# A change to a kernel

A Trainium2 kernel in raw Bass. Each change is traced through the code before it is run; then its result is given, and at the end why.

## The inputs

From the reference program:

~~~python
D_MODEL = 1024
BATCH = 1
SEQ = 512
DEPTH = 2
DEC_BATCH = 8
DEC_SEQ = 1
PAST_LEN = 4096
PAGE_SIZE = 128
N_META = 16
N_MIXERS = 2
N_RET_LAYERS = (DEPTH + 1) // 2
N_CONV_LAYERS = DEPTH // 2
RET_HEADS = 4
RET_DK = D_MODEL // RET_HEADS
RET_DV = 2 * RET_DK
RET_VDIM = RET_HEADS * RET_DV
RET_IN = 2 * D_MODEL + 2 * RET_VDIM
RET_CHUNK = 128
ROPE_BASE = 10000.0
CONV_DIM = D_MODEL
CONV_WIDTH = 3
D_FF = 2816
FFN_CONV_WIDTH = 3
NORM_EPS = 1e-6
GN_EPS = 1e-6
kernel_name = "retnet_shortconv_convffn_decoder_step"
_drawn_inputs = setup_inputs
def setup_inputs(seed: int = 0) -> dict:
    key = jax.random.key(seed)
    ks = jax.random.split(key, 20)
    nrm = jax.random.normal
    f32 = jnp.float32
    return {
        "x_prompt": nrm(ks[0], (BATCH, SEQ, D_MODEL), f32),
        "x_sample": nrm(ks[1], (DEC_BATCH, DEC_SEQ, D_MODEL), f32),
        "state_ret": 0.05 * nrm(ks[2], (N_RET_LAYERS, DEC_BATCH, RET_HEADS, RET_DK, RET_DV), f32),
        "state_conv": nrm(ks[3], (N_CONV_LAYERS, DEC_BATCH, CONV_WIDTH - 1, CONV_DIM), f32),
        "state_ffn": nrm(ks[4], (DEPTH, DEC_BATCH, FFN_CONV_WIDTH - 1, D_FF), f32),
        "meta_tokens": nrm(ks[5], (N_META, D_MODEL), f32),
        "norm_mix": 1.0 + 0.05 * nrm(ks[6], (DEPTH, D_MODEL), f32),
        "norm_ffn": 1.0 + 0.05 * nrm(ks[7], (DEPTH, D_MODEL), f32),
        "norm_final": 1.0 + 0.05 * nrm(ks[8], (D_MODEL,), f32),
        "w_ret_in": nrm(ks[9], (N_RET_LAYERS, D_MODEL, RET_IN), f32) * D_MODEL ** -0.5,
        "w_ret_out": nrm(ks[10], (N_RET_LAYERS, RET_VDIM, D_MODEL), f32) * RET_VDIM ** -0.5,
        "w_sc_in": nrm(ks[11], (N_CONV_LAYERS, D_MODEL, 3 * CONV_DIM), f32) * D_MODEL ** -0.5,
        "w_sc_conv": nrm(ks[12], (N_CONV_LAYERS, CONV_WIDTH, CONV_DIM), f32) * CONV_WIDTH ** -0.5,
        "w_sc_out": nrm(ks[13], (N_CONV_LAYERS, CONV_DIM, D_MODEL), f32) * CONV_DIM ** -0.5,
        "w_ffn_in": nrm(ks[14], (DEPTH, D_MODEL, 2 * D_FF), f32) * D_MODEL ** -0.5,
        "w_ffn_conv": nrm(ks[15], (DEPTH, FFN_CONV_WIDTH, D_FF), f32) * FFN_CONV_WIDTH ** -0.5,
        "b_ffn_conv": 0.02 * nrm(ks[16], (DEPTH, D_FF), f32),
        "w_ffn_out": nrm(ks[17], (DEPTH, D_FF, D_MODEL), f32) * D_FF ** -0.5,
    }
def setup_inputs(seed=0):
    import zlib
    import numpy as np
    out = dict(_drawn_inputs(seed))
    spreads = {}
    factors = {'b_ffn_conv': 3.849}
    for name, (base, spread) in spreads.items():
        noise = np.random.default_rng([zlib.crc32(name.encode()), seed]).standard_normal(out[name].shape)
        drawn = base * np.exp(spread * noise) if base else spread * noise
        out[name] = __import__('jax').numpy.asarray(drawn.astype(out[name].dtype))
    for name, factor in factors.items():
        out[name] = (out[name] * factor).astype(out[name].dtype)
    return out
~~~

## The kernel

This version passes the check below. Parts that the changes do not touch are left out, as marked.

~~~python
from contextlib import ExitStack
import numpy as np
import concourse.bass as bass
from concourse import mybir
F32 = mybir.dt.float32
F32R = mybir.dt.float32r
ACT = mybir.ActivationFunctionType
ALU = mybir.AluOpType
P = 128
D = 1024
KD = D // P
N_META, SEQ, NB = 16, 512, 8
TP = N_META + SEQ
T = TP + NB
HEADS, DK, DV = 4, 256, 512
VDIM = HEADS * DV
DFF = 2816
JF = DFF // P
# ... lines 19 to 24 left out
DEC_Q, DEC_ROW = N_LATE, 2 * N_LATE
DEC_STATE, DEC_TAIL, DEC_MASK = DEC_ROW + 5, DEC_ROW + 6, DEC_ROW + 30
DEC_STACK, DEC_ALL = DEC_MASK + 1, DEC_MASK + 25
TILE = 32
C_RET = 8
N_RET = T - C_RET
X_HALVES = ((0, C_RET + N_RET // 2), (C_RET + N_RET // 2, N_RET // 2))
N_SC = T - 12
UNIT = 1024
NR, NS = 2, 4
U_HEAD = 16
U_FFN_IN = [HEADS * U_HEAD, HEADS * U_HEAD + 44 + 22 + 24 + 8]
U_FFN_OUT = [u + 44 for u in U_FFN_IN]
U_SC_IN = U_FFN_OUT[0] + 22
# ... lines 39 to 45 stand in the diff
DOWN = PAIR_A + PAIR_B
XW_RET = X_SETUP + 8 * HEADS
XW_FFN = [XW_RET + 8, XW_RET + 24]
XW_SC = XW_RET + 16
N_CONST = 9
STACK_ZERO = N_CONST + 2
QL_ZERO = N_CONST + 3
ONES_SET = N_CONST + 5
Z_AT = (2, 4, 7, 8)
SEED = 3
FIN_A = (0, 256)
FIN_B = (256, 520)
FIN_SQ = (0, 1, 3, 4)
FIN_STAT = (6, 1, 7)
# ... lines 60 to 62 left out
def build(nc, io):
    ctx = ExitStack()
    def sem(name):
        return ctx.enter_context(nc.semaphore(name))
    def sb(name, shape, dt=F32, scope=ctx):
        return scope.enter_context(nc.sbuf_tensor(name, shape, dt))
    with ctx:
        X = sb("x_res", [P, KD, T])
        with ExitStack() as s0:
            YT = sb("y_t", [P, KD, 520], scope=s0)
# ... lines 73 to 80 left out
        CF = sb("ffn_consts", [P, JF, FF_ROWS])
# ... lines 82 to 95 left out
        with ExitStack() as s1:
            SQ = sb("x_squares", [P, KD, T], scope=s1)
        with ExitStack() as s2:
            with ExitStack() as s3:
                VH = sb("v_rows_hi", [P, 4, DV], F32R, scope=s3)
                VL = sb("v_rows_lo", [P, 4, DV], F32R, scope=s3)
            ZRH = sb("ret_z_hi", [P, 4, N_RET], F32R, scope=s2)
            ZRL = sb("ret_z_lo", [P, 4, N_RET], F32R, scope=s2)
            S = sb("states", [P, NB, 2 * DV], scope=s2)
            O = sb("q_k_or_out", [P, 4, T], scope=s2)
            Q, K = O[:, 0:2, :], O[:, 2:4, :]
            with ExitStack() as s6:
                V = sb("v_rows", [P, 5, DV], scope=s6)
                PR = sb("scores", [P, PCOL[4]], scope=s6)
                VS = sb("v_tail_stack", [P, DV], F32R, scope=s6)
            VB = sb("v_bcast", [P, NB, DV], scope=s2)
            KT = sb("k_tail_stack", [P, DK], F32R, scope=s2)
            with ExitStack() as s7:
                KNH = sb("k_rows_hi", [P, 4, DK], F32R, scope=s7)
                KNL = sb("k_rows_lo", [P, 4, DK], F32R, scope=s7)
            G = sb("gate", [P, 4 * N_RET], scope=s2)
            SE = sb("scores_end", [P, 24], scope=s2)
            SS = sb("scores_end_stack", [P, 24], F32R, scope=s2)
            SH = sb("sample_rows_hi", [P, DV], F32R, scope=s2)
            QG = sb("dec_q", [P, 2, NB], scope=s2)
            ONE_OF = sb("sample_ones", [P, 2, TILE], scope=s2)
            KD8 = sb("dec_k", [P, 2, NB], scope=s2)
            DEC = sb("decay", [P, DEC_ALL], scope=s2)
            QL = sb("late_q_decayed", [P, 2, N_LATE + NB], scope=s2)
            COS = sb("cos_r", [P, T], scope=s2)
# ... lines 126 to 131 stand in the diff
        with ExitStack() as s5:
            YN = sb("y_rows", [P, 4, D], scope=s5)
            YS = sb("y_samples", [P, KD, NB], scope=s5)
        const_in, ffn_in, tab_in = sem("const_in"), sem("ffn_in"), sem("tab_in")
        x_in = [sem(f"x_in{k}") for k in range(KD)]
        raw_in = [sem(f"raw_in{r}") for r in range(NR)]
        dec_in = sem("dec_in")
        s_in = [sem(f"s_in{b}") for b in range(NB)]
        s_out = [sem(f"s_out{b}") for b in range(NB)]
        v_sent, kv_sent, copied, sent = (
            sem("v_sent"), sem("kv_sent"), sem("copied"), sem("sent"))
        vb_in = [sem(f"vb_in{half}") for half in range(2)]
        head_stored, rows_seen = sem("head_stored"), sem("rows_seen")
        const_ready = sem("const_ready")
        unit_done = sem("unit_done")
        mix_in = sem("mix_in")
        part_in = [sem(f"first_part_in{n}") for n in range(2)]
# ... lines 149 to 174 left out
        g_rs, g_lin, z_mul, z_lo = sem("g_rs"), sem("g_lin"), sem("z_mul"), sem("ret_z_lo_ready")
# ... lines 176 to 178 left out
        ys_out, ys_sent = sem("ys_out"), sem("ys_sent")
# ... lines 180 to 199 left out
        w_all = io["w_units"]
        block = ctx.enter_context(nc.Block())
        @block.gpsimd
        def _(pool):
# ... lines 204 to 208 left out
            pool.memset(HL[:, KD * T:].bitcast(F32), 0.0).then_inc(const_ready, 1)
            pool.memset(HT[:], 0.0).then_inc(const_ready, 1)
            pool.memset(TMP[:, 3, 0:NB], 0.0).then_inc(const_ready, 1)
            pool.wait_ge(const_ready, 1)
            pool.affine_select(out=IDENT[:], in_=IDENT[:], compare_op=ALU.not_equal, fill=1.0, base=0,
                               pattern=[[-1, P]], channel_multiplier=1).then_inc(const_ready, 1)
            pool.memset(SEEDT[:, 0:1], 0.0).then_inc(unit_done, NS)
            pool.memset(SEEDT[:, 1:2], 0.0).then_inc(hi_ready, NR)
            pool.memset(SEEDT[:, 2:3], 0.0).then_inc(lo_ready, NR)
            pool.memset(SEEDT[:, 3:4], 0.0).then_inc(up_read, SEED)
            pool.memset(SEEDT[:, 4:5], 0.0).then_inc(sc_read, SEED)
            pool.memset(ONE_OF[:], 0.0).then_inc(const_ready, 1)
            pool.memset(KT[:].bitcast(F32), 0.0).then_inc(const_ready, 1)
            pool.memset(QL[:, :, N_LATE:], 0.0).then_inc(const_ready, 1)
# ... lines 223 to 230 stand in the diff
                need = m * i + (c + 1)
                sp.wait_ge(hi_ready, need)
                sp.wait_ge(lo_ready, need)
                if c == U_SC_IN + 4:
                    sp.sem_inc(head_stored, 1)
                src = w_all[bass.ds(m * i + c, 1)].rearrange("o p n -> (o p) n")
                sp.dma_start(RAW[:, c % NR, :], src).then_inc(raw_in[c % NR], 16)
            def in_heads(h, n):
                if 6 <= n <= 9:
                    sp.wait_ge(tail_read, 4 * h + (n - 5))
                load(n, U_HEAD, h)
            def x_tile(k):
                sp.dma_start(X[:, k, :], io["x_all"][:, k, :]).then_inc(x_in[k], 16)
            st_in = io["state_ret"][0].rearrange("b h (i e) v -> b h i (e v)", e=2)
            st_out = io["ret_s"][0].rearrange("b h (i e) v -> b h i (e v)", e=2)
            kv_dst = io["ret_p"][0, 0].rearrange("h (i e) v -> h i (e v)", e=2)
# ... lines 247 to 252 left out
            in_heads(0, 1)
            for k in range(4, KD):
                x_tile(k)
            in_heads(0, 2)
            sp.dma_start(COS[:], io["cos"]).then_inc(tab_in, 16)
            sp.dma_start(SIN[:], io["sin"]).then_inc(tab_in, 16)
            in_heads(0, 3)
            sp.dma_start(CD[:], io["model_consts"]).then_inc(const_in, 16)
            sp.dma_start(CF[:], io["ffn_consts"]).then_inc(ffn_in, 16)
            def ffn_in_unit(l, i, n):
                load(U_FFN_IN[l] + 4 * i + n)
            def next_unit(h, n):
                if h < HEADS - 1:
                    in_heads(h + 1, n)
                else:
                    ffn_in_unit(0, 0, n)
            def store_state(h, b):
                sp.wait_ge(s_upd, NB * h + (b + 1))
                sp.dma_start(st_out[b, h], S[:, b, :]).then_inc(s_out[b], 16)
            def head(h, first, last):
                def load_state(b):
# ... lines 274 to 290 stand in the diff
                sp.wait_ge(v_tail, 4 * h + 4)
                sp.dma_start(VSCR, V[16:24, 4, :]).then_inc(v_sent, 16)
                for n in range(11, 14):
# ... lines 294 to 316 stand in the diff
            for l in range(2):
# ... lines 318 to 329 stand in the diff
                    load(U_FFN_OUT[l] + n)
                    if n == 4:
                        sp.wait_ge(gf_kept, JF * (l + 1))
                        sp.dma_start(io["ffn_last"][l], GF[l][:].rearrange("p t j -> p (t j)")).then_inc(sent, 16)
            ffn_units(0)
            with sp.Fori(0, 4) as i:
                for n in range(6):
                    load(U_SC_IN + n, 6, i)
            for n in range(8):
                load(U_SC_OUT + n)
            sp.wait_ge(gc_kept, KD)
            sp.dma_start(io["conv_last"], GC[:].rearrange("p t j -> p (t j)")).then_inc(sent, 16)
            ffn_units(1)
            for b in range(4):
                sp.wait_ge(rows_dve, FIN_ROWS[b])
                sp.wait_ge(rows_act, FIN_ROWS[b])
                sp.dma_start(io["y_prompt"][0, P * b:P * (b + 1), :], YN[:, b, :]).then_inc(sent, 16)
            sp.wait_ge(copied, 48)
            sp.wait_ge(sent, 16 * (4 + 2 + 1))
            sp.wait_ge(ys_sent, 16)
        @block.tensor
        def _(pe):
            mm = pe.matmul
            def three(s, w, lhs, xh, xl, first, last):
                wh, wl = lhs
                for n, (a, b) in enumerate(((wh, xh), (wh, xl), (wl, xh))):
                    lo = 0
                    for half, at, n_col in spans(w):
                        out = mm(PS[:, 2 * s + half, at:at + n_col], a, b[:, lo:lo + n_col],
                                 start=first and n == 0, stop=last and n == 2)
# ... lines 360 to 425 left out
            def head(h, first, last):
# ... lines 427 to 440 left out
                def samples(b0):
# ... lines 442 to 448 left out
                for n in range(4, 8):
                    if n > 5:
                        samples(4 * (n - 6))
# ... lines 452 to 571 left out
                for p, kks in ((0, (0, 1)), (1, (0, 1)), (0, (2, 3)), (1, (2, 3)), (2, (0, 1, 2, 3)), (3, (0, 1, 2, 3))):
# ... lines 573 to 579 left out
                    for kk in kks:
                        if p == 0:
                            pe.wait_ge(z_lo, 4 * h + (kk + 1))
# ... lines 583 to 586 left out
            for h in range(HEADS):
                head(h, h == 0, h == HEADS - 1)
            def ffn(l, norm):
# ... lines 590 to 593 left out
                def body(i, first):
                    if first:
                        pe.wait_ge(x_written, x_all - 2)
                        pair_of_k(c0, PAIR_A, u0, w, h_ready=8 * norm, between=lambda: norm_statistic(norm, x_all, n_in))
                        pe.wait_ge(rstd, norm + 1)
                    else:
                        pe.wait_ge(up_read, 2 * i + (JF * l + SEED))
                        pair_of_k(c0, PAIR_A, u0, w, 4, i)
                        pe.wait_ge(gate_read, 2 * i + JF * l)
                    pair_of_k(c0 + 4, PAIR_B, u0 + 2, wo, 4, i)
                body(0, True)
                with pe.Fori(1, JF // 2) as i:
                    body(i, False)
                parts = ((0, 256, 256), (1, 0, 264)) if l == 1 else spans(wo)
                def down(t, c, j, kk, only=None):
                    at = kk * 512 + t * P
                    wh, wl = WH[:, c % NS, at:at + P], WL[:, c % NS, at:at + P]
                    for q, (a, z) in enumerate(((wh, ZH), (wh, ZL), (wl, ZH))):
                        lo = 0
                        for half, to, n_col in parts:
                            if only in (None, half):
                                out = mm(PS[:, 2 * DOWN[t] + half, to:to + n_col], a, z[:, j, lo:lo + n_col],
                                         start=j == 0 and q == 0, stop=j == JF - 1 and q == 2)
                            lo += n_col
                    return out
                for n in range(22 if l == 0 else 20):
# ... lines 620 to 625 left out
                    for kk, t in order:
                        j = 2 * v + kk
                        if g == 0 and t == 0:
                            pe.wait_ge(ff_lo, JF * l + 8 * l + j + 1)
                        if j == 0:
                            if g == 1:
                                pe.wait_ge(x_written, XW_FFN[l] - 8 + t + 1)
                            elif t == 0:
                                pe.wait_ge(up_read, JF * (l + 1) + SEED)
                            elif t >= 2:
                                pe.wait_ge(gate_read, JF * (l + 1) + t - 3)
# ... lines 637 to 642 left out
            def final(down):
# ... lines 644 to 652 left out
                def row_squares(tile, half, first=False, last=False):
                    for b in (2 * half, 2 * half + 1):
                        out = mm(PS[:, FIN_STAT[half], 300 + b:301 + b], TMP[:, tile, b * P:b * P + P], MEAN_D[:, 0:1],
                                 start=first and b == 2 * half, stop=last and b == 2 * half + 1)
                    return out
                def sample_squares(tile, first=False, last=False):
                    return mm(PS[:, FIN_STAT[2], 308:316], MEAN_D[:], TMP[:, tile, SEQ:SEQ + NB], start=first, stop=last)
# ... lines 660 to 665 left out
                for t in finish(1):
                    if t == 0:
# ... lines 668 to 671 left out
                        row_squares(FIN_SQ[3], 0, last=True).then_inc(fin_stat, 1)
# ... lines 673 to 687 left out
                row_squares(FIN_SQ[3], 1, last=True).then_inc(fin_stat, 1)
# ... lines 689 to 698 left out
                sample_squares(FIN_SQ[3], last=True).then_inc(fin_stat, 1)
            ffn(0, 1)
            w = N_SC // 2
            def sc_body(i, first):
                for pair in range(2):
                    for which in range(3):
                        slots = PAIRS[(pair + which) % 2]
                        n = pair * 6 + which * 2
                        if first and n == 0:
                            pe.wait_ge(x_written, XW_FFN[0] - 2)
                            pair_of_k(12, slots, U_SC_IN, w, h_ready=16,
                                      between=lambda: norm_statistic(2, XW_FFN[0], N_SC))
# ... lines 711 to 716 left out
            with pe.Fori(1, 2) as i:
                sc_body(i, False)
            for n in range(8):
# ... lines 720 to 728 left out
                for kk in range(4):
                    k = 4 * half + kk
                    if pair == 0:
                        pe.wait_ge(ff_lo, JF + k + 1)
                    for e in range(2):
                        out = three(slots[e], w, lhs_pair(c, kk, e), ZH[:, k, :], ZL[:, k, :], k == 0, k == KD - 1)
# ... lines 735 to 737 left out
        def _(act):
            fn = act.activation
            act.dma_start(MIX[:], io["mix_gain"].rearrange("p k o -> p (k o)")).then_inc(mix_in, 16)
            def split_hi(c, m=0, i=0):
                act.wait_ge(unit_done, m * i + (c + 1))
                rounds = c // NR + 1
                act.wait_ge(raw_in[c % NR], (16 * m // NR) * i + 16 * rounds)
                fn(WH[:, c % NS, :], RAW[:, c % NR, :], ACT.Copy).then_inc(hi_ready, 1)
# ... lines 746 to 777 left out
            split_hi(1)
# ... lines 779 to 785 left out
            split_hi(2)
            square_x(3)
            square_x(4)
            split_hi(3)
            for k in range(5, KD):
                square_x(k)
            split_hi(NS)
            fn(SEEDT[:, 6:7], EPST[:], ACT.Sqrt).then_inc(warm, 1)
            split_hi(NS + 1)
# ... lines 795 to 798 left out
            def outer(h, b):
                if b == 0:
                    act.wait_ge(z_mul, 8 * h + 8)
                if b in (0, NB // 2):
                    act.wait_ge(vb_in[b // (NB // 2)], 16 * h + 16)
                if b >= 2:
                    act.wait_ge(s_upd, 8 * h + (b - 1))
                for e in range(2):
                    at = (b % 2) * 1024 + e * DV
                    fn(G[:, at:at + DV], VB[:, b, :], ACT.Copy, scale=KD8[:, e, b:b + 1]).then_inc(samp_kv, 1)
            def head(h, first, last):
# ... lines 810 to 816 left out
                if first:
                    split_hi(2 + NS, U_HEAD, h)
                    fold(0)
                else:
                    split_hi(NS, U_HEAD, h)
                    split_hi(1 + NS, U_HEAD, h)
                    fold(0)
                    split_hi(2 + NS, U_HEAD, h)
                split_hi(3 + NS, U_HEAD, h)
                fold(4)
                split_hi(4 + NS, U_HEAD, h)
# ... lines 828 to 841 left out
                    act.wait_ge(prep_step, 12)
                act.wait_ge(knat_done, 2 * h + 1)
                for j in range(4):
                    src = PS[:, (6, 6, 7, 7)[j], (j % 2) * DK:(j % 2 + 1) * DK]
                    fn(KNH[:, j, :], src, ACT.Copy, scale=DEC[:, DEC_ROW + j:DEC_ROW + j + 1]).then_inc(kn_ready, 1)
                act.wait_ge(knat_done, 2 * h + 2)
                act.wait_ge(const_ready, STACK_ZERO)
                for at in (0, 64):
                    fn(KT[at:at + 16, :], PS[0:16, 3, 0:DK], ACT.Copy, scale=DEC[0:16, DEC_ROW + 4:DEC_ROW + 5]).then_inc(kt_hi, 1)
                act.wait_ge(v_tail, 4 * h + 4)
                act.wait_ge(vs_base, h + 1)
                for at in (0, 32):
                    fn(VS[at:at + 24, :], V[0:24, 4, :], ACT.Copy).then_inc(vs_hi, 1)
                act.wait_ge(p_ready, 5 * h + 5)
# ... lines 856 to 865 stand in the diff
                    act.wait_ge(inner_done, 4 * h + (dt + 1))
                    at = 1024 * INNER[dt] + CUT + C_RET
                    fn(O[:, dt, C_RET:], PS[:].rearrange("p b n -> p (b n)")[:, at:at + N_RET], ACT.Copy).then_inc(o_ready, 1)
                split_hi(8 + NS, U_HEAD, h)
                act.wait_ge(kv_sent, 16 * h + 16)
                for dt in range(4):
                    act.wait_ge(o_cent, 4 * h + (dt + 1))
                    fn(TMP[:, dt, 0:N_RET], O[:, dt, C_RET:], ACT.Square).then_inc(o_sq, 1)
                split_hi(9 + NS, U_HEAD, h)
                act.wait_ge(gstat_done, 2 * h + 2)
                root(3, N_RET // 2, halves(TMP[:, 4, 0:N_RET]), g_std)
                def silu(t):
                    act.wait_ge(g_lin, 4 * h + (t + 1))
                    g = G[:, t * N_RET:(t + 1) * N_RET]
                    fn(g, g, ACT.Silu).then_inc(g_silu, 1)
                def z_round(dt):
                    act.wait_ge(z_mul, 8 * h + Z_AT[dt])
                    fn(ZRH[:, dt, :], O[:, dt, C_RET:], ACT.Copy).then_inc(z_hi, 1)
                silu(0)
                silu(1)
                z_round(0)
                z_round(1)
                silu(2)
                silu(3)
                z_round(2)
                z_round(3)
                split_hi(10 + NS, U_HEAD, h)
                split_hi(11 + NS, U_HEAD, h)
# ... lines 894 to 901 stand in the diff
                            norm_tile(k, 1, C_RET, N_RET, D_FFN)
                if last:
                    split_hi(15 + NS, U_HEAD, h)
            for h in range(HEADS):
                head(h, h == 0, h == HEADS - 1)
# ... lines 907 to 920 stand in the diff
                        j = 2 * i + t
                        fn(TMP[:, 2 + t, 0:n_out - NB], TMP[:, t, 2:n_out - 6], ACT.Identity,
                           bias=CF[:, bass.ds(j, 1), FF_BIAS + l], scale=CF[:, bass.ds(j, 1), FF_CONV + 3 * l]).then_inc(conv_some, 1)
                        fn(TMP[:, 2 + t, n_out - NB:n_out], CF[:, bass.ds(j, 1), 16 * l:16 * l + NB].rearrange("p o b -> p (o b)"),
                           ACT.Copy).then_inc(conv_some, 1)
                    split_hi(u0 + 2 + NS, 4, i)
                    for t in range(2):
# ... lines 928 to 942 stand in the diff
                    if m % 11 == 10 and (g is not None or m == 10):
                        for k in range(4 * (m // 11), 4 * (m // 11) + 4):
                            act.wait_ge(x_written, XW_FFN[l] - 8 + k + 1)
                            norm_tile(k, norm_no, c, n, g)
                    c_u = U_FFN_OUT[l] + m + NS
                    if c_u < U_ALL:
                        split_hi(c_u)
            ffn(0, 1)
            down_norm(0, 2, 12, N_SC, D_MIX + 1)
            def sc_body(i, first):
                for pair in range(2):
                    for n in range(4):
                        split_hi(U_SC_IN + NS + 6 * pair + n, 12, i)
                        if first and pair == 0 and n == 0:
                            act.wait_ge(stat_done, 3)
                            root(3, N_SC // 2, halves(R[:, 12:]), rstd)
                    for t in range(2):
                        j = 4 * i + 2 * pair + t
                        act.wait_ge(sc_read, 12 * i + (SEED + 6 * pair + 3 + t))
                        fn(TMP[:, 2 + t, 2:N_SC - NB], TMP[:, t, 0:N_SC - NB - 2], ACT.Copy,
                           scale=CD[:, bass.ds(j, 1), D_CONV]).then_inc(conv_some, 1)
                        fn(TMP[:, 2 + t, N_SC - NB:N_SC], CD[:, bass.ds(j, 1), D_STATE:D_STATE + NB].rearrange("p o b -> p (o b)"),
                           ACT.Copy).then_inc(conv_some, 1)
                    for n in range(4, 6):
                        split_hi(U_SC_IN + NS + 6 * pair + n, 12, i)
                    for t in range(2):
                        act.wait_ge(sc_read, 12 * i + (SEED + 6 * pair + 5 + t))
                        fn(ZH[:, bass.ds(4 * i + 2 * pair + t, 1), :].rearrange("p o n -> p (o n)"), TMP[:, 2 + t, 0:N_SC],
                           ACT.Copy).then_inc(ff_hi, 1)
            sc_body(0, True)
            with act.Fori(1, 2) as i:
                sc_body(i, False)
            for n in range(8):
                split_hi(U_SC_OUT + NS + n)
# ... lines 977 to 1002 left out
            act.wait_ge(fin_rn, 1)
            act.wait_ge(fin_t, 2)
            fin_rows(0, 1, 2)
            for t in range(2, 4):
                fin_square(1, t)
                fin_scale(1, t)
            act.wait_ge(fin_t, 4)
            fin_rows(1, 1, 6)
            act.wait_ge(fin_stat, 2)
            fn(RN[:, 2:4], PS[:, FIN_STAT[1], 302:304], ACT.Sqrt, bias=EPST[:]).then_inc(fin_root, 1)
            act.wait_ge(fin_rn, 2)
            act.wait_ge(fin_t, 6)
            fin_rows(2, 1, 3)
            act.wait_ge(fin_t, 8)
# ... lines 1017 to 1022 stand in the diff
            def split_lo(c, m=0, i=0):
                dve.wait_ge(hi_ready, m * i + (NR + c + 1))
                tt(WL[:, c % NS, :], RAW[:, c % NR, :], WH[:, c % NS, :].bitcast(F32), ALU.subtract).then_inc(lo_ready, 1)
            def norm_tile(k, norm, c, n, g):
                if g is not None:
                    dve.wait_ge(h_hi, 8 * norm + k)
                    stt(h_cols(HL, k, c, n), X[:, k, c:c + n], CD[:, k, g:g + 1], h_cols(HH, k, c, n).bitcast(F32),
                        ALU.mult, ALU.subtract).then_inc(h_lo, 1)
                dve.wait_ge(h_sq, 8 * norm + k + 1)
                if k == 1:
                    tt(TMP[:, 2, 0:n], TMP[:, 0, 0:n], TMP[:, 1, 0:n], ALU.add).then_inc(ss_sum, 1)
                elif k > 1:
                    dve.wait_ge(ss_sum, 7 * norm + k - 1)
                    tt(TMP[:, 2, 0:n], TMP[:, 2, 0:n], TMP[:, k % 2, 0:n], ALU.add).then_inc(ss_sum, 1)
# ... lines 1037 to 1081 left out
            def prepare(dst, s0, s1, w0, w1, bias, n):
# ... lines 1083 to 1085 left out
                c = G[:, JF * NB:(JF + n) * NB].rearrange("p (j b) -> p j b", b=NB)
# ... lines 1087 to 1095 left out
            def prepare_all():
                dve.wait_ge(ffn_in, 16)
                for l in range(2):
                    st = CF[:, :, 16 * l:16 * l + 16].rearrange("p j (b r) -> p j r b", r=2)
                    w0 = FF_CONV + 3 * l
                    prepare(CF[:, :, 16 * l:16 * l + NB], st[:, :, 0, :], st[:, :, 1, :], CF[:, :, w0:w0 + 1],
                            CF[:, :, w0 + 1:w0 + 2], CF[:, :, FF_BIAS + l:FF_BIAS + l + 1], JF)
# ... lines 1103 to 1116 left out
            def update(h, b):
                dve.wait_ge(samp_kv, 16 * h + (2 * b + 2))
                at = (b % 2) * 1024
                stt(S[:, b, :], S[:, b, :], DEC[:, DEC_STATE:DEC_STATE + 1], G[:, at:at + 1024], ALU.mult, ALU.add).then_inc(s_upd, 1)
            def head(h, first, last):
# ... lines 1122 to 1241 left out
                def z_rest(dt):
                    dve.wait_ge(z_hi, 4 * h + (dt + 1))
                    tt(ZRL[:, dt, :], O[:, dt, C_RET:], ZRH[:, dt, :].bitcast(F32), ALU.subtract).then_inc(z_lo, 1)
# ... lines 1245 to 1262 left out
                gate_linear(3)
                z_product(2)
                z_product(3)
                z_rest(2)
                z_rest(3)
                split_lo(NS + 10, U_HEAD, h)
                split_lo(NS + 11, U_HEAD, h)
                for p in range(4):
                    dve.wait_ge(unit_done, U_HEAD * h + (NS + 13 + p))
                    for e in range(2):
                        x = halves(X[:, 2 * p + e, C_RET:])
                        tt(x, x, slot(PAIRS[p % 2][e], N_RET // 2), ALU.add).then_inc(x_written, 1)
                    if not (last and p == 3):
                        split_lo(NS + 12 + p, U_HEAD, h)
# ... lines 1277 to 1284 stand in the diff
                head(h, h == 0, h == HEADS - 1)
# ... lines 1286 to 1304 stand in the diff
                    split_lo(u0 + 1 + NS, 4, i)
                    for t in range(2):
                        j = 2 * i + t
                        dve.wait_ge(up_read, 2 * i + (JF * l + SEED + t + 1))
                        ts(GF[l][:, :, bass.ds(j, 1)].rearrange("p n o -> p (n o)"), TMP[:, t, n_in - 10:n_in], 1.0, None, ALU.mult).then_inc(gf_kept, 1)
                        dve.wait_ge(conv_some, 4 * i + ((2 * JF + 16) * l + 2 * t + 2))
                        stt(TMP[:, 2 + t, 0:n_out - NB], TMP[:, t, 3:n_out - 5], CF[:, bass.ds(j, 1), FF_CONV + 3 * l + 1],
                            TMP[:, 2 + t, 0:n_out - NB], ALU.mult, ALU.add).then_inc(conv_sum, 1)
                    for t in range(2):
                        j = 2 * i + t
                        dve.wait_ge(conv_sum, 4 * i + (2 * JF * l + 2))
                        stt(TMP[:, 2 + t, 0:n_out], TMP[:, t, 4:n_in], CF[:, bass.ds(j, 1), FF_CONV + 3 * l + 2],
                            TMP[:, 2 + t, 0:n_out], ALU.mult, ALU.add).then_inc(conv_sum, 1)
                    split_lo(u0 + 2 + NS, 4, i)
                    dve.wait_ge(conv_sum, 4 * i + (2 * JF * l + 4))
                    dve.wait_ge(unit_done, 4 * i + (u0 + NS + 4))
                    for t in range(2):
                        tt(halves(TMP[:, t, 4:n_in]), slot(PAIR_B[t], n_out // 2), halves(R[:, c0 + 4:]), ALU.mult).then_inc(gate_read, 1)
                    split_lo(u0 + 3 + NS, 4, i)
                    for t in range(2):
                        dve.wait_ge(gate_read, 2 * i + (JF * l + t + 1))
                        dve.wait_ge(ff_silu, 2 * i + (JF * l + t + 1))
                        tt(TMP[:, 2 + t, 0:n_out], TMP[:, 2 + t, 0:n_out], TMP[:, t, 4:n_in], ALU.mult).then_inc(ff_mul, 1)
                    for t in range(2):
                        dve.wait_ge(ff_hi, 2 * i + ((JF + 8) * l + t + 1))
# ... lines 1330 to 1337 stand in the diff
                for m in range(22):
                    c_u = U_FFN_OUT[l] + m + NS
                    if m % 11 == 10 and (g is not None or m == 10):
                        grp = m // 11
                        for t in range(5):
                            if t < 3:
                                dve.wait_ge(down_done, 6 * l + 3 * grp + t + 1)
                            elif t == 3:
                                dve.wait_ge(unit_done, c_u + 1)
                            if t < 4:
                                if l == 0:
                                    x, part = halves(X[:, t + 4 * grp, T - n_out:]), slot(DOWN[t], n_out // 2)
                                else:
                                    x = X[:, t, T - n_out:]
# ... lines 1352 to 1359 left out
            down_norm(0, 2, 12, N_SC, D_MIX + 1)
            R2 = TMP[:, 4, 0:N_SC]
            def sc_body(i, first):
                w = N_SC // 2
                for pair in range(2):
# ... lines 1365 to 1373 left out
                    else:
                        dve.wait_ge(ff_hi, 4 * i + (JF + 2 * pair))
                    dve.wait_ge(unit_done, 12 * i + (U_SC_IN + NS + n0 + 2))
                    for t in range(2):
                        tt(halves(TMP[:, t, 0:N_SC]), slot(PAIRS[pair][t], w), halves(R2), ALU.mult).then_inc(sc_read, 1)
# ... lines 1379 to 1382 left out
                    for t in range(2):
                        u = halves(TMP[:, t, 0:N_SC])
                        tt(u, u, slot(PAIRS[1 - pair][t], w), ALU.mult).then_inc(sc_read, 1)
                    for t in range(2):
                        j = 4 * i + 2 * pair + t
                        dve.wait_ge(sc_read, 12 * i + (SEED + n0 + 3 + t))
                        ts(GC[:, :, bass.ds(j, 1)].rearrange("p n o -> p (n o)"), TMP[:, t, N_SC - 10:N_SC], 1.0, None, ALU.mult).then_inc(gc_kept, 1)
                        dve.wait_ge(conv_some, 8 * i + (2 * JF + 4 * pair + 2 * t + 2))
                        a = TMP[:, 2 + t, 2:N_SC - NB]
                        stt(a, TMP[:, t, 1:N_SC - NB - 1], CD[:, bass.ds(j, 1), D_CONV + 1], a, ALU.mult, ALU.add).then_inc(sc_step, 1)
                    dve.wait_ge(sc_step, 12 * i + (2 + n0 + 2))
                    for t in range(2):
                        j = 4 * i + 2 * pair + t
                        a = TMP[:, 2 + t, 2:N_SC]
                        stt(a, TMP[:, t, 2:N_SC], CD[:, bass.ds(j, 1), D_CONV + 2], a, ALU.mult, ALU.add).then_inc(sc_step, 1)
                    dve.wait_ge(sc_step, 12 * i + (2 + n0 + 4))
                    for t in range(2):
                        a = TMP[:, 2 + t, 0:N_SC]
# ... lines 1401 to 1404 left out
                    for t in range(2):
                        a = halves(TMP[:, 2 + t, 0:N_SC])
                        tt(a, a, slot(PAIRS[pair][t], w), ALU.mult).then_inc(sc_read, 1)
                    split_lo(U_SC_IN + NS + n0 + 5, 12, i)
                    for t in range(2):
                        dve.wait_ge(ff_hi, 4 * i + (JF + 2 * pair + t + 1))
                        z = bass.ds(4 * i + 2 * pair + t, 1)
                        tt(ZL[:, z, :].rearrange("p o n -> p (o n)"), TMP[:, 2 + t, 0:N_SC],
                           ZH[:, z, :].rearrange("p o n -> p (o n)").bitcast(F32), ALU.subtract).then_inc(ff_lo, 1)
            sc_body(0, True)
            with dve.Fori(1, 2) as i:
                sc_body(i, False)
            for n in range(8):
                if n % 2 == 1:
                    dve.wait_ge(unit_done, U_SC_OUT + n + NS + 1)
                    for t in range(2):
                        x = halves(X[:, n - 1 + t, 12:])
                        tt(x, x, slot(PAIRS[(n // 2) % 2][t], N_SC // 2), ALU.add).then_inc(x_written, 1)
# ... lines 1423 to 1475 left out
            tt(YS[:], YT[:, :, SEQ:], R[:, 0:NB].rearrange("p (o b) -> p o b", o=1).broadcast_to(wide), ALU.mult).then_inc(ys_out, 1)
def shape_constants():
# ... lines 1478 to 1482 left out
    lg = np.log(1.0 - 2.0 ** (-5.0 - np.arange(HEADS)))
    p, n = np.arange(P), np.arange(TP)
    decay = np.zeros((HEADS, P, DEC_ALL), np.float32)
    diff = n[None, 0:N_LATE] - p[:, None]
    for h in range(HEADS):
# ... lines 1488 to 1500 left out
def weight_units(w_ret_in, w_ret_out, w_sc_in, w_sc_out, w_ffn_in, w_ffn_out):
# ... lines 1502 to 1506 left out
    for h in range(HEADS):
# ... lines 1508 to 1516 left out
    for l in range(2):
        for i in range(JF // 2):
# ... lines 1519 to 1535 left out
_OUTS = [("y_prompt", (1, SEQ, D)), ("y_sample", (P, KD * NB)), ("ret_p", (1, 1, HEADS, DK, DV)),
         ("ret_s", (1, NB, HEADS, DK, DV)), ("ffn_last", (2, P, 10 * JF)), ("conv_last", (P, 10 * KD)),
         ("ffn_s0", (2, NB, DFF)), ("conv_s0", (NB, D))]
def kernel(**inputs):
# ... lines 1540 to 1542 left out
    arrays, io = {}, {}
# ... lines 1544 to 1552 left out
    given.update(shape_constants())
    for name, a in given.items():
        a = np.ascontiguousarray(a)
        arrays[f"in_{name}_dram"] = a
        io[name] = nc.dram_tensor(f"in_{name}_dram", a.shape, mybir.dt.from_np(a.dtype), kind="ExternalInput").ap()
    for name, shape in _OUTS:
        io[name] = nc.dram_tensor(f"out_{name}_dram", shape, F32, kind="ExternalOutput").ap()
    build(nc, io)
    r = _run(nc, [arrays], core_ids=[0])
    out = {name: np.asarray(r.results[0][f"out_{name}_dram"]) for name, _ in _OUTS}
    ffn = out["ffn_last"].reshape(2, P, 10, JF).transpose(0, 2, 3, 1).reshape(2, 10, DFF)
    conv = out["conv_last"].reshape(P, 10, KD).transpose(1, 2, 0).reshape(10, D)
    y_sample = out["y_sample"].reshape(P, KD, NB).transpose(2, 1, 0).reshape(NB, 1, D)
    return (out["y_prompt"], y_sample, out["ret_p"], out["ret_s"],
            conv[None, None, 0:2], np.stack([out["conv_s0"], conv[2:]], axis=1)[None],
            ffn[:, None, 0:2], np.stack([out["ffn_s0"], ffn[:, 2:]], axis=2))
~~~

## The check

Each version is built for the chip and then run in the instruction-level simulator with its race detector on. The run must end, and the outputs must be finite and agree with the reference within bounds. A version can fail by a data race, a semaphore race, a deadlock, NaN or inf, wrong values, a read of memory that it has not written, or a refusal by the build. The simulator fills memory that was never written with NaN and refuses most reads of bytes that still belong to an earlier tile.

## Change 1, to the kernel above

~~~diff
--- before.py
+++ after.py
@@ -39,7 +39,8 @@
 U_SC_OUT = U_SC_IN + 24
 U_ALL = U_FFN_OUT[1] + 22
 X_SETUP = 0
-UPDATES = (((), (0, 1), (2, 3), (4, 5, 6, 7)), ((0, 1), (2, 3), (), ()))
+UPDATES = ((), (0, 1), (2, 3), (4, 5, 6, 7))
+FFN_UPDATES = ((0, 1, 2, 3), (4, 5, 6, 7))
 PAIR_A, PAIR_B = (1, 2), (0, 3)
 PAIRS = (PAIR_A, PAIR_B)
 INNER = (1, 2, 3, 1)
@@ -126,6 +127,7 @@
             SIN = sb("sin_r", [P, T], scope=s2)
         with ExitStack() as s4:
             ZH = sb("z_hi", [P, JF, N_SC], F32R, scope=s4)
+            sb("z_gap", [P, 888], scope=s4)
             ZL = sb("z_lo", [P, JF, N_SC], F32R, scope=s4)
             GF = [sb(f"ffn_last{l}", [P, 10, JF], scope=s4) for l in range(2)]
             GC = sb("conv_last", [P, 10, KD], scope=s4)
@@ -223,8 +225,6 @@
             pool.wait_ge(const_ready, N_CONST + 1)
             for g in range(2):
                 pool.memset(ONE_OF[:, g, 24 + 4 * g:26 + 4 * g], 1.0).then_inc(const_ready, 1)
-            pool.wait_ge(ys_out, 1)
-            pool.dma_start(io["y_sample"], YS[:].rearrange("p k b -> p (k b)")).then_inc(ys_sent, 16)
         @block.sync
         def _(sp):
             def load(c, m=0, i=0):
@@ -274,17 +274,15 @@
                     if not first:
                         sp.wait_ge(s_out[b], 16 * h)
                     sp.dma_start(S[:, b, :], st_in[b, h]).then_inc(s_in[b], 16)
-                if not first:
-                    for b in range(4):
-                        load_state(b)
-                for n in range(4, 6):
-                    in_heads(h, n)
+                if first:
+                    for n in range(4, 6):
+                        in_heads(h, n)
                 if first:
                     sp.wait_ge(ss_sum, 7)
                 else:
                     sp.wait_ge(s_upd, NB * h)
                 sp.dma_start(DEC[:], io["decay"][h]).then_inc(dec_in, 16)
-                for b in range(0 if first else 4, NB):
+                for b in range(NB):
                     load_state(b)
                 for n in range(6, 11):
                     in_heads(h, n)
@@ -294,23 +292,24 @@
                     in_heads(h, n)
                 sp.wait_ge(kv_ready, h + 1)
                 sp.dma_start(kv_dst[h], KV).then_inc(kv_sent, 16)
+                in_heads(h, 14)
                 sp.wait_ge(v_sent, 16 * h + 16)
                 sp.wait_ge(inner_done, 4 * h + 4)
                 for half in range(2):
                     b = half * NB // 2
                     sp.dma_start(VB[:, b:b + NB // 2, :], VSCR[b:b + NB // 2, :].partition_broadcast(P)).then_inc(vb_in[half], 16)
-                for n in range(14, 16):
-                    in_heads(h, n)
-                for n in range(2):
+                in_heads(h, 15)
+                for n in range(4):
                     next_unit(h, n)
-                for p in range(4):
-                    for b in UPDATES[last][p]:
-                        store_state(h, b)
-                    if p in (1, 2):
-                        next_unit(h, 1 + p)
                 if last:
-                    ffn_in_unit(0, 1, 0)
-                    for b in range(4, NB):
+                    for n in range(2):
+                        ffn_in_unit(0, 1, n)
+                else:
+                    for p in (1, 2):
+                        for b in UPDATES[p]:
+                            store_state(h, b)
+                        next_unit(h, 3 + p)
+                    for b in UPDATES[3]:
                         store_state(h, b)
             for h in range(HEADS):
                 head(h, h == 0, h == HEADS - 1)
@@ -318,12 +317,16 @@
                 sp.dma_start(io["ffn_s0"][l], io["state_ffn"][l, :, 1, :]).then_inc(copied, 16)
             sp.dma_start(io["conv_s0"], io["state_conv"][0, :, 1, :]).then_inc(copied, 16)
             def ffn_units(l):
-                if l == 1:
-                    for n in range(4):
-                        ffn_in_unit(l, 0, n)
-                for n in range(1 if l == 0 else 0, 4):
-                    ffn_in_unit(l, 1, n)
-                with sp.Fori(2, JF // 2) as i:
+                if l == 0:
+                    for i in range(2):
+                        ffn_in_unit(l, i + 1, 2)
+                        for b in FFN_UPDATES[i]:
+                            store_state(HEADS - 1, b)
+                        ffn_in_unit(l, i + 1, 3)
+                        if i == 0:
+                            for n in range(2):
+                                ffn_in_unit(l, 2, n)
+                with sp.Fori(3 if l == 0 else 0, JF // 2) as i:
                     for n in range(4):
                         load(U_FFN_IN[l] + n, 4, i)
                 for n in range(22):
@@ -856,10 +859,10 @@
                 act.wait_ge(ss_set, 1)
                 for at in (0, 64):
                     fn(SS[at:at + 24, :], SE[0:24, :], ACT.Copy).then_inc(ss_hi, 1)
-                split_hi(5 + NS, U_HEAD, h)
                 for e in range(2):
                     act.wait_ge(mid_done, 2 * h + e + 1)
                     fn(KM[:, e * DV:(e + 1) * DV], PS[:, 6 + e, :], ACT.Copy).then_inc(mid_ready, 1)
+                split_hi(5 + NS, U_HEAD, h)
                 split_hi(6 + NS, U_HEAD, h)
                 split_hi(7 + NS, U_HEAD, h)
                 for dt in range(4):
@@ -894,8 +897,9 @@
                 for p in range(4):
                     if not (last and p == 3):
                         split_hi(12 + p + NS, U_HEAD, h)
-                    for b in UPDATES[last][p]:
-                        outer(h, b)
+                    if not last:
+                        for b in UPDATES[p]:
+                            outer(h, b)
                     if last:
                         for k in (2 * p, 2 * p + 1):
                             act.wait_ge(x_written, XW_RET - 8 + k + 1)
@@ -907,14 +911,13 @@
             def ffn(l, norm_no):
                 c0, n_in = (8, 528) if l == 0 else (12, 524)
                 n_out, u0 = n_in - 4, U_FFN_IN[l]
-                def body(i, first):
+                def body(i, first, samples=()):
                     split_hi(u0 + NS, 4, i)
                     if first:
                         act.wait_ge(stat_done, norm_no + 1)
                         root(3, n_in // 2, halves(R[:, c0:]), rstd)
-                    if first and l == 0:
-                        for b in range(4, NB):
-                            outer(HEADS - 1, b)
+                    for b in samples:
+                        outer(HEADS - 1, b)
                     split_hi(u0 + 1 + NS, 4, i)
                     for t in range(2):
                         act.wait_ge(up_read, 2 * i + (JF * l + SEED + t + 1))
@@ -928,15 +931,16 @@
                         act.wait_ge(conv_sum, 4 * i + (2 * JF * l + 3 + t))
                         fn(TMP[:, 2 + t, 0:n_out], TMP[:, 2 + t, 0:n_out], ACT.Silu).then_inc(ff_silu, 1)
                     split_hi(u0 + 3 + NS, 4, i)
-                    if first and l == 0:
-                        for b in range(NB):
-                            act.wait_ge(s_out[b], 16 * HEADS)
                     for t in range(2):
                         act.wait_ge(ff_mul, 2 * i + (JF * l + t + 1))
                         fn(ZH[:, bass.ds(2 * i + t, 1), 0:n_out].rearrange("p o n -> p (o n)"), TMP[:, 2 + t, 0:n_out],
                            ACT.Copy).then_inc(ff_hi, 1)
-                body(0, True)
-                with act.Fori(1, JF // 2) as i:
+                body(0, True, FFN_UPDATES[0] if l == 0 else ())
+                if l == 0:
+                    body(1, False, FFN_UPDATES[1])
+                    for b in range(NB):
+                        act.wait_ge(s_out[b], 16 * HEADS)
+                with act.Fori(2 if l == 0 else 1, JF // 2) as i:
                     body(i, False)
             def down_norm(l, norm_no, c, n, g):
                 for m in range(22):
@@ -1017,6 +1021,8 @@
             fin_rows(3, 1, 5)
             act.wait_ge(fin_stat, 3)
             fn(R[:, 0:NB], PS[:, FIN_STAT[2], 308:316], ACT.Sqrt, bias=EPST[:]).then_inc(fin_root, 1)
+            act.wait_ge(ys_out, 1)
+            act.dma_start(io["y_sample"], YS[:].rearrange("p k b -> p (k b)")).then_inc(ys_sent, 16)
         @block.vector
         def _(dve):
             tt, ts, stt = dve.tensor_tensor, dve.tensor_scalar, dve.scalar_tensor_tensor
@@ -1277,8 +1283,9 @@
                     if last:
                         for k in (2 * p, 2 * p + 1):
                             norm_tile(k, 1, C_RET, N_RET, D_FFN)
-                    for b in UPDATES[last][p]:
-                        update(h, b)
+                    if not last:
+                        for b in UPDATES[p]:
+                            update(h, b)
                 if last:
                     split_lo(NS + 15, U_HEAD, h)
             for h in range(HEADS):
@@ -1286,19 +1293,18 @@
             def ffn(l, norm_no):
                 c0, n_in = (8, 528) if l == 0 else (12, 524)
                 n_out, w, u0 = n_in - 4, n_in // 2, U_FFN_IN[l]
-                def body(i, first):
+                def body(i, first, samples=()):
                     split_lo(u0 + NS, 4, i)
                     if first:
                         dve.wait_ge(rstd, norm_no + 1)
                         dve.reciprocal(R[:, c0:], R[:, c0:]).then_inc(r_ready, 1)
                         dve.wait_ge(r_ready, norm_no + 1)
-                        if l == 0:
-                            for b in range(4, NB):
-                                update(HEADS - 1, b)
                         if l == 1:
                             dve.wait_ge(ff_hi, JF + 8)
                     else:
                         dve.wait_ge(ff_hi, 2 * i + (JF + 8) * l)
+                    for b in samples:
+                        update(HEADS - 1, b)
                     dve.wait_ge(unit_done, 4 * i + (u0 + NS + 2))
                     for t in range(2):
                         tt(halves(TMP[:, t, 0:n_in]), slot(PAIR_A[t], w), halves(R[:, c0:]), ALU.mult).then_inc(up_read, 1)
@@ -1330,8 +1336,10 @@
                         z = bass.ds(2 * i + t, 1)
                         tt(ZL[:, z, 0:n_out].rearrange("p o n -> p (o n)"), TMP[:, 2 + t, 0:n_out],
                            ZH[:, z, 0:n_out].rearrange("p o n -> p (o n)").bitcast(F32), ALU.subtract).then_inc(ff_lo, 1)
-                body(0, True)
-                with dve.Fori(1, JF // 2) as i:
+                body(0, True, FFN_UPDATES[0] if l == 0 else ())
+                if l == 0:
+                    body(1, False, FFN_UPDATES[1])
+                with dve.Fori(2 if l == 0 else 1, JF // 2) as i:
                     body(i, False)
             def down_norm(l, norm_no, c, n, g):
                 n_out = 524 - 4 * l
~~~

### Trace

**1. The hunks, in order.**
- `UPDATES` becomes one tuple; `FFN_UPDATES` is new.
- `z_gap` `[P, 888]` goes between `ZH` and `ZL`, moving `ZL`, `GF`, `GC` up 3552 bytes.
- Pool loses the `y_sample` DMA.
- SP head: units 4 and 5 of a later head load in the previous head; all eight states load after `DEC`.
- SP head: unit 14 goes ahead of the `VB` loads. Units 0 to 3 of the next head precede the stores; the last head stores nothing.
- `ffn_units(0)` stores the last head's states.
- ACT: `split_hi(5 + NS)` follows the `KM` copies.
- ACT and DVE: the last head's `outer`/`update` run in FFN bodies 0 and 1. The `s_out` wait follows body 1; the loops start at 2.
- ACT issues the `y_sample` DMA.

**2. Does the gap put `ZL` clear of `S`?** T = 536, N_RET = 528, N_SC = 524. After `s3` closes, offsets from the scope base are:
- `ZRH` 0 to 8448, `ZRL` to 16896, `S` to 49664 (32768 bytes);
- `O` to 58240, then, `s6` closed, `VB` to 74624, `KT` to 75648;
- `G` to 84096, `SE` and `SS` to 84288, `SH` to 86336, `QG` to 86400, `ONE_OF` to 86656, `KD8` to 86720, then `DEC`.

In `s4`, `ZH` takes 22·524·4 = 46112 and the gap ends at 46112 + 3552 = 49664, exactly the end of `S`. `ZL` runs to 95776. All these sizes are multiples of 32. `ZL` therefore never touches `S`.

**3. Can `ZH` overwrite a state not yet stored?** A column block j is 2096 bytes. Blocks 0 to 7 end at 16768, below 16896. Block 8 is the first on `S`, and body 4 writes it. ACT passes `act.wait_ge(s_out[b], 16 * HEADS)` after body 1, hence before body 2. Blocks 0 to 3, written without that wait, lie on `ZRH`, whose PE reads finished before the output units completed and x was written.

**4. Can `ZL` overwrite inputs of the late updates?** Bodies 0 and 1 write blocks 0 to 3: 49664 to 58048, inside `O` and below `VB` at 58240. Block 4 reaches 60144 and does hit `VB`, but in body 2. By then DVE has passed `dve.wait_ge(samp_kv, 16 * h + (2 * b + 2))` for b = 7, so ACT's reads of `VB` and `KD8` are complete. `G` begins at block 12 and `DEC` near block 17, much later. `O` was last read by `z_round` and `z_rest`, before the FFN.

**5. Does `GF` now land on something live in body 0?** `GF[0]` starts at 95776. `DEC` starts at 86720 with `DEC_ALL` = 2·N_LATE + 55 words; reaching 95776 needs N_LATE above 1100, while `diff` indexes N_LATE out of 528 positions. So `DEC` is not under it. `QL`, `COS` or `SIN` may be, and those belong to the heads, before this point. The scope's overall growth cannot be totalled because N_LATE and lines 73 to 95 are left out; it is at most 3552 bytes.

**6. Non-last head, SP order, h = 0.** A load of c needs both splits of c − 2, from NR = 2. Units 16 to 19 need splits 14 to 17. ACT splits 17 and then runs `outer` 0 and 1; DVE splits 17 and updates 0 and 1. The stores of 0 and 1 need `s_upd` 1 and 2, so they go. Unit 20 needs split 18; stores 2 and 3 need `s_upd` 4; unit 21 needs split 19, whose raw data was already loaded. Stores 4 to 7 follow `outer` 4 to 7. The next head skips units 4 and 5 since `if first:` guards them, so each unit is loaded once and in order. `next_unit(h, 3 + p)` yields 4 and 5.

**7. Do earlier loads let the next head run into this one?** Split 20 is `split_hi(NS, U_HEAD, h)` in the next ACT head, after all outers; on DVE the matching split also follows all updates. PE therefore cannot use unit 4 earlier than that. State loads keep `sp.wait_ge(s_out[b], 16 * h)`, and `DEC` keeps the `s_upd` wait. Units 6 onward come after the states, which `samples` uses at n = 6 and 7. That is sound.

**8. Unit 14 before `VB`.** It needs split 12. ACT reaches `split_hi(8 + NS)` after four `inner_done` waits, before its `kv_sent` wait; the KV DMA is issued ahead anyway. Nothing printed before split 12 waits on `vb_in`; only `outer` does. Unit 15 needs split 13, which needs `kv_sent`, already issued. No cycle is visible. DVE's matching split is in left-out lines.

**9. The moved split of unit 9.** Could `mid_done` need unit 9? ACT now waits for `mid_done` first. Sizes suggest units 4 to 7 are the value projection and 8 to 11 the gate. A cycle needs PE to consume unit 9, or DVE to run `split_lo` of 9, before work that feeds the middle product. Lines 452 to 571 and 1122 to 1241, which decide it, are left out; the printed lines show no cycle. This remains the residual doubt.

**10. Last head and FFN, SP.** Units 64 to 69 load in turn; 69 needs split 67, the ACT `split_hi(15 + NS)` after the norm tiles. Unit 70 needs split 68, at the head of body 0. Stores 0 to 3 need `s_upd` 25 to 28, produced by body 0 after split 68. Unit 71 needs split 69, then 72 and 73 need 70 and 71. Unit 74 needs split 72; stores 4 to 7 need body 1's updates, which need split 72 and `ff_hi` 2 from body 0. Unit 75 needs 73. `Fori(3, ...)` begins at 64 + 12 = 76, needing split 74, which ACT does in body 1. For l = 1 the loop from 0 gives all 44 units.

**11. ACT against DVE in body 0.** ACT does `root` before `outer`, so DVE's `rstd` wait is met. `outer(3, 2)` waits `s_upd` 25, from `update(3, 0)`, which needs `samp_kv` 50: `outer` 0 gives it. b = 4 in body 1 waits `vb_in[1]` and 27. The two halves of `G` alternate under that wait. `z_mul` 32 covers the first overwrite of the gate. At body 1's end each `s_out` reaches 64: four stores each, all issued by SP.

**12. The `y_sample` DMA.** ACT signals the final `fin_root` before waiting `ys_out`, so DVE can finish. SP still waits `ys_sent` 16. ACT may issue DMAs by the Trainium skill's DMA page, and `MIX` is loaded that way already.

**13. Weighing.** No fault follows from the printed lines. The riskiest new access is `ZL` blocks 0 to 3 and `ZH` written while states are still being updated and stored; `sb("z_gap", [P, 888], scope=s4)` and the `s_out` wait before body 2 close it. The unseen place of DVE's split of unit 9 leaves some deadlock risk. The forecast is a pass.

Verdict before the run: it passes the check (chance of passing: 83 in 100).

### Result

The version passed the check. It also gave the right result on a Trainium2 chip.

## Why change 1 passed

A near version read memory that it had not written, or went out of bounds:

~~~text
RuntimeError: Attempt to read data for sbuf tensor states (id: 30) accessed memory that's potentially conflicting with
  - ffn_last0 (line 69, 
~~~

From that version to this one:

~~~diff
--- before.py
+++ after.py
@@ -128,8 +128,8 @@
         with ExitStack() as s4:
             ZH = sb("z_hi", [P, JF, N_SC], F32R, scope=s4)
+            sb("z_gap", [P, 888], scope=s4)
+            ZL = sb("z_lo", [P, JF, N_SC], F32R, scope=s4)
             GF = [sb(f"ffn_last{l}", [P, 10, JF], scope=s4) for l in range(2)]
             GC = sb("conv_last", [P, 10, KD], scope=s4)
-            sb("z_gap", [P, 360], scope=s4)
-            ZL = sb("z_lo", [P, JF, N_SC], F32R, scope=s4)
         with ExitStack() as s5:
             YN = sb("y_rows", [P, 4, D], scope=s5)
~~~

Bodies 0 and 1 of `ffn(0, 1)` run while the last head's states are still live, so no bytes of the new scope that those bodies write may lie on `S`. From the common base, `S` spans bytes 16896 to 49664. `ZH` ends at 46112, and its first block on `S`, block 8, is written in body 4, behind `act.wait_ge(s_out[b], 16 * HEADS)`.

`GF[0]` has no such delay: body 0 already writes it, at `.then_inc(gf_kept, 1)`. What keeps it off `S` is its place after `ZL`; `sb("z_gap", [P, 888], scope=s4)` directly after `ZH` keeps `ZL`, whose first blocks bodies 0 and 1 write, off `S`: 46112 + 3552 = 49664. `ZL` then starts at the end of `S` and `GF[0]` at 95776.

The near version placed `GF` right after `ZH`, at 46112, inside state 7 (45568 to 49664). Body 0 wrote it, while `update` of state 7 reads `S[:, 7, :]` only in body 1. The message, cut off as printed, names `states` and `ffn_last0`; the printed part does not name the reading instruction, likely `update` or the store. Its smaller gap still put `ZL` at 49664, if sizes are padded to 32 bytes, so only the order differed in effect. The rule, that live buffers in reused SBUF must not overlap, comes from the code and the message. The near version on a chip: not run.

The trace in hindsight. The forecast was right. Step 5 decided it: it places `GF[0]` at 95776 and asks what is still live there. Steps 2 to 4 close `ZH` and `ZL`; their offsets recount, 49664 for the end of `S`, 16768 for `ZH` block 8, 58048 for `ZL` block 4. The semaphore counts of steps 6, 10 and 11 also recount: 25 to 28, 50, 27 and 64. 

Step 5 left the scope total open, and its `QL`, `COS` or `SIN` remark was a guess at placement. Steps 8 and 9 rested on left-out lines for DVE's splits and the middle product. The pass settles these for this build: it fits, and no cycle arises from moving `split_hi(5 + NS)` or unit 14.

To carry over. When work on an earlier scope's buffers is deferred into a phase that reuses their SBUF, lay out every buffer of the new scope in bytes, small ones included, and compare its first write with the last read of what lies beneath.
